# A change to a kernel

A Trainium2 kernel in raw Bass. Each change is traced through the code before it is run; then its result is given, and at the end why.

## The inputs

From the reference program:

~~~python
D_MODEL = 1024
BATCH = 1
SEQ = 256
DEPTH = 1
CONV_A_WIDTH = 512
CONV_A_K = 3
DN_HEADS = 8
DN_DK = 128
DN_DV = 128
DN_CONV_K = 5
CHUNK = 64
DN_QK = DN_HEADS * DN_DK
DN_VW = DN_HEADS * DN_DV
N_BRANCH = 2
D_FF = 2816
N_MOD = 9
EPS = 1e-6
SPLIT_SIZES = (
    CONV_A_WIDTH,
    CONV_A_WIDTH,
    CONV_A_WIDTH,
    2 * DN_QK + DN_VW,
    DN_VW,
    4 * DN_HEADS,
    N_BRANCH * D_MODEL,
)
IN_COLS = sum(SPLIT_SIZES)
SPLIT_OFFSETS = tuple(int(v) for v in np.cumsum(SPLIT_SIZES)[:-1])
DEPTH_2 = 2
N_META = 16
RMS_EPS = 1e-6
D_FF_2 = 4 * D_MODEL
N_EVEN = (DEPTH_2 + 1) // 2
N_ODD = DEPTH_2 // 2
RWKV_HEAD = 64
RWKV_WIDTH = D_MODEL // 2
RWKV_HEADS = RWKV_WIDTH // RWKV_HEAD
DECAY_RANK = 64
ICLR_RANK = 64
GATE_RANK = 128
GN_EPS = RWKV_HEAD * 1e-5
POOL_WIDTH = D_MODEL - RWKV_WIDTH
POOL_WINDOWS = (2, 4, 8, 16)
POOL_GROUPS = len(POOL_WINDOWS)
POOL_GROUP_W = POOL_WIDTH // POOL_GROUPS
EVEN_IN = SHIFT_WIDTH + POOL_WIDTH
DIFF_HEADS = 8
SUBLN_EPS = 1e-5
def setup_inputs(seed=0):
    out = dict(first_inputs(seed))
    for name, value in second_inputs(seed + 1).items():
        if name != "x":
            out[name + "_2"] = value
    return out
def setup_inputs(seed=0):
    import zlib
    import numpy as np
    out = dict(_drawn_inputs(seed))
    spreads = {}
    factors = {'norm_ffn1': 4.367,
     'dn_norm': 35.334,
     'norm_ffn2': 29.41,
     'ev_w_up_2': 2.985,
     'ev_a0_2': 3.246,
     'ev_k_k_2': 102.653,
     'ev_ln_b_2': 3.651,
     'norm_mix': 3.01}
    for name, (base, spread) in spreads.items():
        noise = np.random.default_rng([zlib.crc32(name.encode()), seed]).standard_normal(out[name].shape)
        drawn = base * np.exp(spread * noise) if base else spread * noise
        out[name] = __import__('jax').numpy.asarray(drawn.astype(out[name].dtype))
    for name, factor in factors.items():
        out[name] = (out[name] * factor).astype(out[name].dtype)
    return out
~~~

## The kernel

This version passes the check below. Parts that the changes do not touch are left out, as marked.

~~~python
from contextlib import ExitStack
import numpy as np
import concourse.bass as bass
from concourse import mybir
F32 = mybir.dt.float32
F32R = mybir.dt.float32r
ALU = mybir.AluOpType
ACT = mybir.ActivationFunctionType
AX = mybir.AxisListType
P = 128
D = 1024
DT = D // P
T1 = 256
META = 16
T2 = T1 + META
# ... lines 16 to 19 left out
HEADS = 8
SLAB_K = 8
SLAB_N = 256
RING = 4
# ... lines 24 to 27 left out
LEVELS = 6
# ... lines 29 to 32 left out
RW = 4
# ... lines 34 to 60 left out
    def add(self, sec, between=()):
        sec.r0, sec.s0, sec.o0 = len(self.raw), self.s, self.o
        sec.t0 = self.taken[sec.taker]
# ... lines 64 to 89 left out
        half = w.shape[2] // 2
# ... lines 91 to 100 left out
def by_tiles(name, order):
    def pick(arrays, n, g):
        return tiles_of(arrays[name][0])[:, :, order[n] * SLAB_N:(order[n] + 1) * SLAB_N]
    return pick
# ... lines 105 to 111 stand in the diff
ADA_SLABS, UPFRONT, BESIDE_UP, BESIDE_CA = 36, 8, FF1T, 2
ADA_IN_MIX = (UPFRONT + BESIDE_UP) // 2
ADA_LATE = UPFRONT + BESIDE_UP + BESIDE_CA
# ... lines 115 to 123 left out
    S = {}
    def add(name, pairs, pick, kts=K8, between=(), **kw):
        S[name] = plan.add(Section(name, pairs, kts, pick, **kw), between)
# ... lines 127 to 159 left out
    for r, (sec, n, g) in enumerate(plan.raw):
# ... lines 161 to 164 left out
    half = P // 2
# ... lines 166 to 184 left out
def constants():
# ... lines 186 to 198 left out
    place, cols, at0 = {}, [], 0
# ... lines 200 to 214 left out
def build(nc, t, plan, S, const_cols, place):
    with ExitStack() as ctx:
# ... lines 217 to 226 left out
                def _(sp):
                    nums = sorted(s.num for s in stage_sems)
                    first = nums[0]
                    for a, b in zip(nums, nums[1:] + [None]):
                        if b != a + 1:
                            sp.sem_clear(range(first, a + 1))
                            first = b
# ... lines 234 to 238 left out
        w_hi = sb("w_hi", [P, 2, SLAB_K, SLAB_N], F32R)
        w_lo = sb("w_lo", [P, 2, SLAB_K, SLAB_N], F32R)
# ... lines 241 to 259 left out
        banks = [ctx.enter_context(nc.psum_tensor(f"bank{i}", [P, 512], F32)) for i in range(8)]
        def const(name, rows=P):
            a, b = place[name]
            return cst[0:rows, a:b]
# ... lines 264 to 274 left out
        raw_used = sem("raw_used")
        hi_done = sem("hi_done")
        slab_done = sem("slab_done")
# ... lines 278 to 328 left out
        def following(sec, i, U, u, g, last):
            if g + 1 < sec.g:
                return sec, g + 1, numbers(sec, i, U, u, g + 1)
            if not last:
                return sec, 0, numbers(sec, i, U, u + 1, 0)
            k = order.index(sec) + 1
            return (order[k], 0, numbers(order[k], None, 0, 0, 0)) if k < len(order) else None
        def split_hi(act, nxt):
# ... lines 337 to 339 left out
            kt = sec.kts[g]
# ... lines 341 to 343 left out
        def split_lo(dve, nxt):
            if nxt is None:
                return
            sec, g, (r, r_at, s, s_at, landed) = nxt
            kt = sec.kts[g]
            dve.wait_ge(hi_done, s + 1)
            nc.vector.tensor_tensor(w_lo[:, s_at % 2, 0:kt], raw[:, r_at % RING, 0:kt],
                                    w_hi[:, s_at % 2, 0:kt].bitcast(F32), ALU.subtract).then_inc(raw_used, 1)
# ... lines 352 to 358 left out
        def act_pairs(act, sec, take, peeled=1, ahead=False, whole=True):
# ... lines 360 to 371 left out
        def dve_pairs(dve, sec, take, between=None, ahead=False, whole=True):
# ... lines 373 to 384 left out
        def out_bank(sec, u, j):
            return banks[2 * ((sec.o0 + u) % 2) + j]
# ... lines 387 to 393 stand in the diff
                pe.wait_ge(took[sec.taker], at(i, U, sec.t0 + u + 1))
                if sec.other is not None and (i is None or u < 2):
                    pe.wait_ge(took["act" if sec.taker == "dve" else "dve"], sec.other + min(u + 1, 2))
# ... lines 397 to 402 stand in the diff
                    if lead and lead(u, g):
                        n = lead(u, g)
                        nc.tensor.matmul(banks[5][:, 0:n], w_hi[:, s_at % 2, 0, 0:P], xh[:, 0, 0:n], start=True, stop=True)
                    done = begun if i is None and u == 0 and g == 0 else ()
                    rest = [k for k in range(kt) if k not in done]
# ... lines 408 to 419 left out
                    mm.then_inc(slab_done, 1)
# ... lines 421 to 434 left out
        def dve_ada(dve, blk, b, half, r, r_at, landed, k0=0, k1=KA, odd=stat_odd):
# ... lines 436 to 441 left out
            for k in range(k0, k1):
                src, w = ada_raw[:, r_at % RING, k], c_act[:, KA * half + k:KA * half + k + 1]
                part = odd if k % 2 else even
# ... lines 445 to 483 left out
        class Norm:
# ... lines 485 to 508 left out
            def fold(self, dve, u, sq):
# ... lines 510 to 514 left out
                pair = sq[:, 2 * u - 2:2 * u]
# ... lines 516 to 648 left out
        def joined(x, l, side):
            return x.rearrange("p h (n two b) -> p h n two b", two=2, b=1 << l)[:, :, :, side]
# ... lines 651 to 655 left out
        class Inverse:
# ... lines 657 to 691 left out
            def part(self, x, l, c, side):
# ... lines 693 to 717 left out
            def zero(self, eng, on, l):
                a0 = self.at0
# ... lines 720 to 753 left out
            def begin(self, dve):
                a0, rows = self.at0, slice(0, self.C)
                eye = const("eyes")[rows, 0:self.W][:, None, :].broadcast_to([self.C, self.nh, self.W])
                if a0["yu"]:
                    dve.wait_ge(self.on.yu_ready, a0["yu"])
                    dve.wait_ge(self.on.whole_diag, a0["diag"])
                if not self.first:
                    for c in range(2):
                        nc.vector.tensor_copy(self.x[rows, c, :, 0:self.W], eye)
                        nc.vector.tensor_copy(self.y[rows, c, :, 0:self.W], eye).then_inc(self.on.y_done, 1)
                    return
                half = self.W // 2
                masks = const("levels").rearrange("p (l f n) -> p l f n", l=LEVELS, f=2)
                for c in range(2):
                    y = self.y[rows, c, :, 0:self.W]
                    for r in self.quads:
                        mask = masks[r, 0, self.target, 0:half][:, None, :, None].broadcast_to([self.W, self.nh, half, 1])
                        ins = nc.vector.tensor_tensor(joined(self.y[r, c, :, 0:self.W], 0, self.target), joined(self.a_t[r, c, 0:self.nh, r], 0, self.target), mask, ALU.mult)
                    ins.then_inc(self.on.y_half, 1)
                    nc.vector.tensor_copy(joined(y, 0, self.source), joined(eye, 0, self.source))
                    dve.wait_ge(self.on.y_half, a0["half"] + c + 1)
                    nc.vector.tensor_tensor(joined(y, 0, self.target), joined(eye, 0, self.target), joined(y, 0, self.target), ALU.subtract).then_inc(self.on.y_mid, 1)
# ... lines 776 to 781 stand in the diff
                mask = masks[rows, l, self.flip, 0:half].rearrange("p (n b) -> p n b", b=b)[:, None].broadcast_to([self.C, self.nh, half // b, b])
                for c in range(2):
                    dve.wait_ge(self.on.p_ready, a0["p"] + self.nth(l, c))
                    dve.wait_ge(self.on.p_zero, a0["zero"] + self.nth(l, c))
                    nc.vector.tensor_tensor(joined(self.prod[rows, c, :, 0:self.W], l, self.source), self.by_head(self.p_banks[c], 0, b), mask, ALU.mult).then_inc(self.on.p_done, 1)
            def grow(self, dve, l):
                a0, rows, b = self.at0, slice(0, self.C), 1 << l
                for c in range(2):
                    x, y = self.x[rows, c, :, 0:self.W], self.y[rows, c, :, 0:self.W]
                    part = joined(x, l, self.source)
                    dve.wait_ge(self.on.yu_ready, a0["yu"] + self.nth(l, c))
# ... lines 793 to 797 left out
                    part = joined(y, l, self.target)
                    ins = nc.vector.tensor_tensor(part, part, self.by_head(self.y_banks[c], 0, b), ALU.subtract)
                    if self.turned(l):
                        ins.then_inc(self.on.y_mid, 1)
                        dve.wait_ge(self.on.y_mid, a0["mid"] + 2 * l + c + 1)
                        ins = nc.vector.transpose(x, y)
                    ins.then_inc(self.on.y_done, 1)
# ... lines 805 to 870 left out
        def swiglu(ups, down, gate, norm, then, first=False):
# ... lines 872 to 876 left out
            with ExitStack() as c:
# ... lines 878 to 881 left out
                mid = sb(f"mid{q}", [P, DT, L], c=c)
# ... lines 883 to 886 left out
                with nc.Block() as block:
                    @block.sync
                    def _(sp):
                        if first:
                            opening_sp(sp)
                        load_to(sp, down.r0 + 12 + RING)
                    @block.scalar
                    def _(act):
                        def take(up, n0, i, u, U):
                            n, b = at(i, U, n0 + u), (up.o0 + u) % 2
                            outputs_ready(act, up, i, u, U)
                            nc.scalar.activation(act_out[:, b], out_bank(up, u, 0)[:, 0:L], ACT.Silu).then_inc(gated, 1)
                            taken(act, up, i, u, U)
                            nc.scalar.activation(hid_hi[:, bass.ds(n, 1)], hid[:, b:b + 1], ACT.Copy).then_inc(hid_h, 1)
                        if first:
                            opening_act(act)
                        norm.on_act(act, mid, lambda: split_hi_ahead(act, ups[0]), between_at=5 if first else 0)
                        for up, n0 in zip(ups, first_pair):
                            act_pairs(act, up, lambda i, u, U: take(up, n0, i, u, U), ahead=n0 == 0, whole=up is not ups[-1])
                        split_hi_ahead(act, down)
                        take(ups[-1], first_pair[-1], None, ups[-1].pairs - 1, 0)
                        root_tables(act)
                        def square(i, u, U):
                            taken(act, down, None, u, 0)
                            then.square(act, u, sq)
                        act_pairs(act, down, square, ahead=True)
                    @block.gpsimd
                    def _(pool):
                        def body(i, u, last):
                            n, b = at(i, 2, u), (ups[0].o0 + u) % 2
                            pool.wait_ge(hid_h, n + 1)
                            nc.gpsimd.tensor_tensor(hid_lo[:, bass.ds(n, 1)], hid[:, b:b + 1],
                                                    hid_hi[:, bass.ds(n, 1)].bitcast(F32), ALU.subtract).then_inc(hid_l, 1)
                        each_pair(pool, FF1T, 2, body)
# ... lines 921 to 955 left out
                    def _(pe):
                        def after(i, u, U):
                            blk = (ups[0].ada0 + u) // 2
                            if u % 2:
                                pe_ada(pe, at(i, 2 * U, ups[0].r0 + 2 * u + 1), at(i, U // 2, blk), blk % 2)
                        if first:
                            opening_pe(pe)
                        for up in ups:
                            pe_pairs(pe, up, x1_hi, x1_lo, L, after if up.ada0 else None, norm if up is ups[0] else None, U=4 if up.ada0 else up.pairs,
                                     lead=lambda u, g: (0 if u % 2 or u == 0 else 64) if up.ada0 else (64 if u == 0 else 0), busy=0 if up is not ups[0] else 10 if first else UP_BUSY, busy_bank=5)
                        pe_pairs(pe, down, hid_hi, hid_lo, L, lambda i, u, U: then.total(pe, u - 1, sq) if u else None,
                                 tile_ready=lambda k: pe.wait_ge(hid_l, k + 3))
                        then.total(pe, 3, sq)
# ... lines 969 to 989 left out
        def heads4(bank):
            return bank[:].rearrange("p (h n) -> p h n", h=4)
# ... lines 992 to 1040 left out
        with nc.Block() as block:
            @block.sync
            def _(sp):
                sp.dma_start(w_ba[:], t["w_ba"]).then_inc(small, 16)
                sp.dma_start(heads_row[:], t["heads"]).then_inc(small, 16)
                load_to(sp, S["qkv"].r0 + 12 + RING)
            @block.scalar
            def _(act):
# ... lines 1049 to 1090 left out
                def rows_out(n):
                    act.wait_ge(rows_ready, n + 1)
                    act.wait_ge(end_exp if n in KEYS else kr_done, 1)
                    rows = banks[4 + n % 2][:].rearrange("p (c h n) -> p c h n", c=2, h=2)
# ... lines 1095 to 1286 left out
        a_t = [sb(f"a_t{d}", [P, 2, HEADS, P], c=gdn) for d in range(2)]
# ... lines 1288 to 1300 left out
        STEP_BANKS = {0: ((6, 7),) * 6, 1: ((6, 7), (2, 3), (6, 7), (4, 5), (2, 3), (6, 7))}
# ... lines 1302 to 1304 left out
        with nc.Block() as block:
            @block.sync
            def _(sp):
                load_to(sp, S["gates1"].r0 + 1 + RING)
            @block.tensor
            def _(pe):
                def key_gram(q, bank):
                    c, hh = quarter(q)
                    for k in range(4):
                        kt = kv_t[:, hh + k, c * P:(c + 1) * P]
# ... lines 1315 to 1363 left out
                def step_of(d, n):
                    pair = [banks[b] for b in STEP_BANKS[d][n]]
# ... lines 1366 to 1436 left out
            def _(pool):
                pool.wait_ge(a_done, 4)
                inverse[0].clear(pool)
                inverse[0].on_pool(pool)
                pool.wait_ge(a_done, 8)
                inverse[1].clear(pool)
                inverse[1].on_pool(pool)
# ... lines 1444 to 1609 left out
        yb_hi = sb("yb_hi", [P, HEADS, T1], F32R, fin)
        yb_lo = sb("yb_lo", [P, HEADS, T1], F32R, fin)
# ... lines 1612 to 1615 left out
        z_in, gate_in, z_act, gate_act, yb_done, yb_h, yb_l, m_done, m_h, m_l, tb_done = (
# ... lines 1617 to 1621 left out
        with nc.Block() as block:
            @block.sync
            def _(sp):
                sp.wait_ge(spilled, 16 * 8)
                sp.dma_start(four(zt[:]), stored_tiles(0)).then_inc(z_in, 16)
                sp.dma_start(four(gate[:, 0:DT]), stored_tiles(4)).then_inc(gate_in, 16)
                load_to(sp, S["w_out"].r0 + 4 + RING)
            @block.scalar
            def _(act):
# ... lines 1631 to 1658 left out
                def behind_a(i, u, U):
                    if u == 3:
                        split_hi_ahead(act, S["b_out"])
                    if u in (1, 2):
                        half = u - 1
                        act.wait_ge(yb_done, half + 1)
                        nc.scalar.activation(yb_hi[:, 4 * half:4 * half + 4], o_sum[:, 4 * half:4 * half + 4], ACT.Copy).then_inc(yb_h, 1)
# ... lines 1666 to 1678 left out
            def _(pe):
                def head_sums(i, n, U):
                    pe.wait_ge(on_sq, n + 1)
                    if n >= 2:
                        pe.wait_ge(on_ms, n - 1)
                    out = banks[4 + n % 2][:].rearrange("p (a b) -> p a b", a=2)
                    nc.tensor.matmul(out, const("ones"), osq[:, 2 * (n % 2):2 * (n % 2) + 2], start=True, stop=False)
# ... lines 1686 to 1692 stand in the diff
                norm_ffn2.total(pe, 3, sq_f)
            @block.vector
            def _(dve):
# ... lines 1696 to 1706 left out
                def gated_a(u):
                    outputs_ready(dve, S["a_out"], None, u, 0)
                    dve.wait_ge(gate_act, 1)
                    for j in range(2):
                        k = 2 * u + j
                        ins = nc.vector.tensor_tensor(gate[:, k], gate[:, k], out_bank(S["a_out"], u, j)[:, 0:T1], ALU.mult)
                    ins.then_inc(dve_took, 1)
# ... lines 1714 to 1724 left out
                def low_b(half):
                    hs = slice(4 * half, 4 * half + 4)
                    dve.wait_ge(yb_h, half + 1)
                    nc.vector.tensor_tensor(yb_lo[:, hs], o_sum[:, hs], yb_hi[:, hs].bitcast(F32), ALU.subtract).then_inc(yb_l, 1)
# ... lines 1729 to 1738 stand in the diff
                    outputs_ready(dve, S["b_out"], i, u, U)
                    dve.wait_ge(gate_act, 2)
                    for j in range(2):
                        k = 2 * u + j
                        ins = nc.vector.tensor_tensor(tmp_b[:, u % 2, j], gate[:, DT + k], out_bank(S["b_out"], u, j)[:, 0:T1], ALU.mult)
# ... lines 1744 to 1747 left out
                    nc.vector.tensor_tensor(x1_lo[:, 2 * u:2 * u + 2], merged[:, 2 * u:2 * u + 2], x1_hi[:, 2 * u:2 * u + 2].bitcast(F32), ALU.subtract).then_inc(m_l, 1)
# ... lines 1749 to 1840 left out
        r_t, k_t, v_t = ys[:, 0:4], ys[:, 4:8], ys[:, 8:12]
# ... lines 1842 to 1856 left out
        log_w, log_g, reset, e1, e2, e3, bonus = (sb(n, [P, RW, T2], c=pre) for n in ("log_w", "log_g", "reset", "e1", "e2", "e3", "bonus"))
# ... lines 1858 to 1861 left out
        with nc.Block() as block:
            @block.sync
            def _(sp):
                sp.dma_start(w_up[:], t["ev_ups"][:, 0]).then_inc(q["ev_small"], 16)
                sp.dma_start(g_up[:], t["ev_ups"][:, 1]).then_inc(q["ev_small"], 16)
                load_to(sp, S["ev_u"].r0 + 2 + RING)
            @block.scalar
            def _(act):
# ... lines 1870 to 1905 left out
                def take_u(i, n, U):
                    copy(S["ev_u"], n, SHIFTED + 2 * n)
                    if n == 0:
                        for c in range(3):
                            act.wait_ge(q["vr_mm"], c + 1)
                            C = min(P, T2 - c * P)
# ... lines 1912 to 1917 left out
            def _(dve):
# ... lines 1919 to 1928 left out
                def beside(i, n, U):
# ... lines 1930 to 1943 left out
                    if n == 5:
                        nc.vector.tensor_copy(g_fin[:, :, 0:4], log_g[:, :, 63:T2:64])
                        nc.vector.tensor_copy(g_fin[:, :, 4:5], log_g[:, :, T2 - 1:T2])
                        nc.vector.tensor_tensor(log_w[:], log_g[:], log_w[:], ALU.subtract).then_inc(q["ex"], 1)
# ... lines 1948 to 1953 left out
                    if n == 6:
# ... lines 1955 to 1961 left out
                        ins.then_inc(q["bon"], 1)
# ... lines 1963 to 1968 left out
                link(dve, "dve", nc.vector.tensor_tensor(kk_t[:], kk_t[:], e3[:], ALU.mult))
                link(dve, "dve", nc.vector.scalar_tensor_tensor(out=nb_t[:], in0=kk_t[:], scalar=-1.0, in1=nb_t[:], op0=ALU.mult, op1=ALU.mult))
# ... lines 1971 to 1983 stand in the diff
                    for k in range(RW):
                        ks, out = slice(k * P, (k + 1) * P), banks[4 + k][:, 0:T2]
# ... lines 1986 to 1996 left out
                        if n == 5:
                            pe.wait_ge(q["g_out"], k + 1)
                            pe.wait_ge(q["kk_sq"], 1)
                            nc.tensor.matmul(out, const("halves"), e1[:, k], start=True, stop=True).then_inc(q["kk_sum"], 1)
                def beside_u(i, n, U):
                    if n == 0:
                        pe.wait_ge(q["kk_ms"], 1)
                        pe.wait_ge(q["sh_done"], VAL2 + 1)
                        for c in range(3):
                            C = min(P, T2 - c * P)
# ... lines 2007 to 2017 left out
                pe.wait_ge(act_took, 2 + S["ev_u"].t0 + 1)
# ... lines 2019 to 2021 left out
        rb_at, ak_t, rb_t, rk_t = (sb(n, [P, 2, 2 * RW, P], c=ch) for n in ("rb_at", "ak_t", "rb_t", "rk_t"))
# ... lines 2023 to 2038 left out
        diff, sum_a, sum_b = over_x[:, 0, 0:4], over_x[:, 1, 0:4], over_x[:, 1, 4:8]
        dev = over_hi[:, 0:2 * 512].rearrange("p (c n) -> p c n", c=2)
# ... lines 2041 to 2053 stand in the diff
        POOL_BANKS, POOL_TILES = (6, 7, 2, 3), range(4, 8)
        BEGUN = [(j, k) for j in range(2) for k in POOL_TILES]
        end_cols, end4 = slice(2 * P, T2), lambda x: x.rearrange("p (k n) -> p k n", k=RW)
# ... lines 2057 to 2060 left out
        with nc.Block() as block:
            @block.sync
            def _(sp):
                sp.dma_start(pool_wc[:], t["pool_w"]).then_inc(m["pw"], 16)
            @block.tensor
            def _(pe):
                def gram(x, c, pair):
                    left, right = grams[x]
                    cols, (_, c1) = chunk_cols(c), halves_of(c)
                    for par in range(2):
                        ps = slice(64 * par, 64 * par + 64)
                        for k in range(RW):
                            nc.tensor.matmul(banks[pair[par]][:, k * P:(k + 1) * P], left[ps, k, cols], right[ps, k, cols], start=True, stop=True)
                    for par in range(2):
                        ps = slice(64 * par, 64 * par + 64)
                        for k in range(RW):
                            mm = nc.tensor.matmul(banks[pair[par]][0:64, k * P + 64:(k + 1) * P], hats[c][ps, x % 2, k], right[ps, k, c1], start=True, stop=True)
                        mm.then_inc(m["gr"], 1)
# ... lines 2079 to 2094 left out
                def begin_out(tiles):
                    sec = S["ev_out"]
                    r, _, _, s_at, _ = numbers(sec, None, 0, 0, 0)
# ... lines 2098 to 2107 left out
                def end_sums(n, x):
                    nc.tensor.matmul(banks[7][:, 64 * n:64 * (n + 1)], const("halves"), x, start=True, stop=True).then_inc(m["e_sum"], 1)
                def step_of(c):
                    C, cols = min(P, T2 - c * P), chunk_cols(c)
                    has_state, makes_state = c > 0, c < 2
# ... lines 2113 to 2117 left out
                    if has_state:
                        pe.wait_ge(m["st_out"], c)
                        pe.wait_ge(m["hat2"], 2)
                    for k in range(RW):
                        if has_state:
                            nc.tensor.matmul(banks[0][0:C, k * P:(k + 1) * P], kk_t[:, k, cols], state_bd[:, k], start=True, stop=False, skip_group_check=True)
                        for par in range(2):
                            mm = nc.tensor.matmul(of(banks[0], k, par), head(ak, k, par), of(v_rw[:, c], k, par), start=not has_state, stop=True, skip_group_check=True)
                    mm.then_inc(m["rr"], 1)
                    if makes_state:
# ... lines 2128 to 2134 stand in the diff
                    pe.wait_ge(m["rr_out"], c + 1)
                    for k in range(RW):
                        for par in range(2):
                            mm = nc.tensor.matmul(of(banks[1], k, par), head(inv_c, k, par), of(rhs_r, k, par), start=True, stop=True)
                    mm.then_inc(m["ww"], 1)
# ... lines 2140 to 2143 left out
                    pe.wait_ge(m["ww_out"], c + 1)
                    if makes_state:
                        pe.wait_ge(m["kb_out"], 2 * c + 2)
# ... lines 2147 to 2149 left out
                            mm = nc.tensor.matmul(banks[4][:, ks], rows_kb[c][:, 1, ks], v_rw[:, c, ks], start=False, stop=True)
                        mm.then_inc(m["st"], 1)
                        small.products_y(pe, 2 * c)
# ... lines 2153 to 2160 stand in the diff
                            nc.tensor.matmul(banks[5][:, ks], state_bd[:, k], r_t[:, k, cols], start=True, stop=False, skip_group_check=True)
                            for par in range(2):
                                out = banks[5][64 * par:64 * par + 64, ks]
                                nc.tensor.matmul(out, of(w_r, k, par), head(rb, k, par), start=False, stop=False, skip_group_check=True)
                                mm = nc.tensor.matmul(out, of(v_rw[:, c], k, par), head(rk, k, par), start=False, stop=True, skip_group_check=True)
# ... lines 2166 to 2173 stand in the diff
                    mm.then_inc(m["oo"], 1)
                    if makes_state:
                        small.products_y(pe, 2 * c + 1)
                def idle_slab(bank, times):
                    s = S["ev_out"].s0 % 2
                    keep_busy(w_hi[:, s, 0, 0:P], w_hi[:, s, 1], times, bank)
                cols2 = chunk_cols(2)
                for x, (left, right) in enumerate(grams):
                    for par in range(2):
                        ps = slice(64 * par, 64 * par + 64)
                        for k in range(RW):
# ... lines 2185 to 2207 stand in the diff
                        big.products_y(pe, l)
                big.cross_p(pe)
                rows_of_keys(1)
                big.cross_y(pe)
                pe.wait_ge(m["pw"], 16)
                pe.wait_ge(m["pl"], 1)
                pe.wait_ge(m["gr_out"], 12)
                pool_products(0)
                pe.wait_ge(m["kb_out"], 4)
                pool_products(2)
                big.wait_whole(pe)
# ... lines 2219 to 2223 left out
                pe.wait_ge(m["oo_out"], 3)
# ... lines 2225 to 2230 left out
            def _(pool):
                nc.gpsimd.memset(state_bd[:], 0.0).then_inc(m["bd0"], 1)
                big.zero(pool, nc.gpsimd, 1)
                pool.wait_ge(m["gr_act"], 4)
                pool.wait_ge(big.on.p_zero, 2)
                big.clear(pool)
                for l in range(2, LEVELS):
                    big.zero(pool, nc.gpsimd, l)
            @block.scalar
            def _(act):
                def square(c):
                    C = min(P, T2 - c * P)
# ... lines 2243 to 2246 left out
                def root(c):
                    C = min(P, T2 - c * P)
# ... lines 2249 to 2254 left out
                def outputs(c):
                    C = min(P, T2 - c * P)
# ... lines 2257 to 2284 left out
                act.wait_ge(m["oo"], 3)
                nc.scalar.activation(end_o, banks[5][:, 0:64], ACT.Copy).then_inc(m["oo_out"], 1)
# ... lines 2287 to 2291 left out
                high(1)
            @block.vector
# ... lines 2294 to 2303 stand in the diff
                    f_a, f_b = (g_fin[:, :, 2 * c + x:2 * c + x + 1] for x in range(2))
                    fa, fb = f_a.broadcast_to([P, RW, 64]), f_b.broadcast_to([P, RW, 64])
                    if c:
                        for x in (kk_t[:], r_t):
# ... lines 2308 to 2312 left out
                    ins.then_inc(m["hat2"], 1)
                def windows(part):
# ... lines 2315 to 2352 left out
                def solved(c):
                    C = min(P, T2 - c * P)
                    dve.wait_ge(m["ww"], c + 1)
                    nc.vector.tensor_copy(w_r[0:C], banks[1][0:C]).then_inc(m["ww_out"], 1)
                def right_side(c):
                    C = min(P, T2 - c * P)
                    dve.wait_ge(m["rr"], c + 1)
                    nc.vector.tensor_copy(rhs_r[0:C], banks[0][0:C]).then_inc(m["rr_out"], 1)
                def centred(c):
                    C = min(P, T2 - c * P)
                    dve.wait_ge(m["oo_out"], c + 1)
# ... lines 2364 to 2366 left out
                    nc.vector.tensor_tensor(heads8(dev[0:C, c]), heads8(o_rows[0:C, c]), mean, ALU.subtract).then_inc(m["d2"], 1)
                def variance(c):
                    C = min(P, T2 - c * P)
# ... lines 2370 to 2372 left out
                def normed(c):
                    C = min(P, T2 - c * P)
                    inverse_root(dve, m["y"], c + 1, gn[0:C, 2, c], gn[0:C, 3, c], gn[0:C, 4, c], gn[0:C, 5, c])
                    rstd = gn[0:C, 5, c][:, :, None].broadcast_to([C, HEADS, 64])
                    nc.vector.tensor_tensor(heads8(dev[0:C, c]), heads8(dev[0:C, c]), rstd, ALU.mult).then_inc(m["nrm"], 1)
                for n, x in enumerate((nb_t[:], k_t)):
# ... lines 2379 to 2384 stand in the diff
                    tails = [banks[par][0:TAIL, x * RW * TAIL:(x + 1) * RW * TAIL].rearrange("p (k n) -> p k n", k=RW) for x in range(4)]
# ... lines 2386 to 2394 stand in the diff
                    later(l)
                    if l == 5:
# ... lines 2397 to 2407 stand in the diff
                ins.then_inc(m["g_w"], 1)
                def small_p(l):
                    small.zero(dve, nc.vector, l)
                    small.masked(dve, l)
                for c in range(2):
# ... lines 2413 to 2421 left out
                    else:
                        dve.wait_ge(m["z_hi"], 1)
                        nc.vector.tensor_tensor(x_lo[:, 4:8], z_pool, x_hi[:, 4:8].bitcast(F32), ALU.subtract).then_inc(m["z_lo"], 1)
# ... lines 2425 to 2442 left out
                at0 = scaled(0)
# ... lines 2444 to 2464 left out
        def plain(sec, xh, xl, dst, before=None, norm=None, then=None, L=T2, store=None, begun=()):
            late_then = isinstance(then, LateNorm)
            with ExitStack() as c, nc.Block() as block:
                uid[0] += 1
                tile = lambda name, n=L: sb(f"{name}{uid[0]}", [P, DT, n], c=c)
                mid = tile("mid", before.L if before else L) if before or norm else None
                sq = tile("sq") if norm else None
                @block.sync
                def _(sp):
                    load_to(sp, sec.r0 + sec.pairs * sec.g + RING)
                    if store:
                        store(sp, norm)
# ... lines 2477 to 2500 left out
                def _(dve):
                    if before:
                        before.on_dve(dve, mid)
                    dve_pairs(dve, sec, lambda i, u, U: norm.fold(dve, u, sq) if norm else None)
                    if norm:
                        norm.on_dve(dve, mid)
                @block.tensor
                def _(pe):
                    pe_pairs(pe, sec, xh, xl, L, (lambda i, u, U: norm.total(pe, u - 1, sq) if u else None) if norm else None, before, busy=FIRST_BUSY if before else 0, begun=begun)
                    if norm:
                        norm.total(pe, 3, sq)
                    if then:
                        keep_busy(xh[:, 0, 0:P], xh[:, 1, 0:T1], GAP_BUSY + (LATE_BUSY if late_then else 0))
                    if then and not late_then:
                        for u in range(4):
                            then.total(pe, u, sq)
        def mixer_out(sec, layer, tag, hs, L, xh=x_hi, xl=x_lo, begun=()):
            with ExitStack() as c:
                out = sb(f"mixed{tag}", [P, DT, L], c=c)
                norm, then = Norm(out, L, g_row(layer, 1), add_to=hs, folded=True), LateNorm(hs, L, g_row(layer, 2))
                plain(sec, xh, xl, out, norm=norm, then=then, L=L, begun=begun)
            return then
        def mlp(up, down, layer, before, make_then, hs, L, store=None):
# ... lines 2524 to 2526 left out
            rr = sb(f"late_rr{layer}", [P, L], c=whole)
            norm = Norm(out, L, g_row(layer, 3), add_to=hs, folded=True)
            then = make_then()
            with ExitStack() as c:
# ... lines 2531 to 2535 left out
                mid = over_x[:, 1, :, 0:L]
# ... lines 2537 to 2539 left out
                    def _(sp):
                        load_to(sp, down.r0 + down.pairs * down.g + RING)
                        if store:
                            store(sp, norm)
# ... lines 2544 to 2600 left out
                    def _(pe):
                        def one_total(i, u, U):
                            if i is None and u == 14:
                                before.one_total(pe, squares)
                        pe_pairs(pe, up, *x_of(L), L, one_total, norm=before)
                        pe_pairs(pe, down, hid_hi, hid_lo, L, tile_ready=lambda k: pe.wait_ge(s_lo, 2 + k // 2 + 1))
                        norm.total(pe, 3, squares)
                        if then:
                            keep_busy(hid_hi[:, 0, 0:P], hid_hi[:, 1, 0:T1], GAP_BUSY)
                            for u in range(4):
                                then.total(pe, u, squares)
# ... lines 2612 to 2663 left out
        def target(g, kind, j):
# ... lines 2665 to 2674 left out
            def _(sp):
                sp.dma_start(turning[:], t["turning"]).then_inc(a["turn"], 16)
                sp.dma_start(lam_row[:], t["od_lambda_2"]).then_inc(a["lam"], 16)
                load_to(sp, S["od_out"].r0 + 1 + RING)
# ... lines 2679 to 2878 left out
                    nc.vector.scalar_tensor_tensor(out=both(o_at, g), in0=both(o_at, g), scalar=sub_w[:], in1=art[:, 5], op0=ALU.mult, op1=ALU.mult).then_inc(b_["mid"], 1)
# ... lines 2880 to 3010 left out
    plan, S = make_plan()
    vec = np.zeros((P, len(VECTORS), P), np.float32)
    for v, group in enumerate(VECTORS):
        rows = np.concatenate([given[name].reshape(-1, P) for name, _ in group])
# ... lines 3015 to 3034 left out
~~~

## The check

Each version is built for the chip and then run in the instruction-level simulator with its race detector on. The run must end, and the outputs must be finite and agree with the reference within bounds. A version can fail by a data race, a semaphore race, a deadlock, NaN or inf, wrong values, a read of memory that it has not written, or a refusal by the build. The simulator fills memory that was never written with NaN and refuses most reads of bytes that still belong to an earlier tile.

## Change 1, to the kernel above

~~~diff
--- before.py
+++ after.py
@@ -105,7 +105,7 @@
 EV_ORDER = (6, 2, 3, 0, 1, 4, 5)
 NEEDED = P
 GAP_BUSY, LATE_BUSY, FIRST_BUSY, TAIL_BUSY = 40, 32, 20, 8
-TURN_BUSY, FIRST_TURN_BUSY, HATS_BUSY, STEP_BUSY, END_BUSY, OUT_BUSY, MIX_BUSY = 3, 12, 28, 8, 24, 14, 26
+TURN_BUSY, FIRST_TURN_BUSY, HATS_BUSY, SOLVE_BUSY, STEP_BUSY, END_BUSY, OUT_BUSY, MIX_BUSY = 3, 12, 4, 3, 8, 24, 14, 26
 UP_BUSY, RECURRENT_BUSY = 28, 50
 X_BEFORE = 112
 OPEN_BUSY = (2, 5, 9, 7, 3)
@@ -387,7 +387,7 @@
         def keep_busy(stationary, moving, times, bank=7):
             for _ in range(times):
                 nc.tensor.matmul(banks[bank][:, 0:moving.shape[-1]], stationary, moving, start=True, stop=True)
-        def pe_pairs(pe, sec, xh, xl, L, after=None, norm=None, tile_ready=None, U=2, busy=0, begun=(), by_tiles=False, busy_bank=7, lead=None):
+        def pe_pairs(pe, sec, xh, xl, L, after=None, norm=None, tile_ready=None, U=2, busy=0, begun=(), by_tiles=False, busy_bank=7, lead=None, phases=None):
             if norm:
                 tile_ready = lambda k: norm.wait_tile(pe, k)
             def body(i, u, last):
@@ -397,6 +397,19 @@
                 k0 = 0
                 for g, kt in enumerate(sec.kts):
                     r, r_at, s, s_at, _ = numbers(sec, i, U, u, g)
+                    if phases and i is None and u == 0:
+                        pe.wait_ge(hi_done, s + 1)
+                        for phase, (part, x) in enumerate(((w_hi, xh), (w_hi, xl), (w_lo, xh))):
+                            if phase == 2:
+                                pe.wait_ge(raw_used, r + 1 + RING)
+                            for k in range(kt):
+                                if phase < 2:
+                                    phases[phase](k)
+                                for j in range(2):
+                                    mm = nc.tensor.matmul(out_bank(sec, u, j)[:, 0:L], part[:, s_at % 2, k, j * P:(j + 1) * P], x[:, k, 0:L],
+                                                          start=phase == 0 and k == 0, stop=phase == 2 and k == kt - 1)
+                        mm.then_inc(slab_done, 1)
+                        continue
                     pe.wait_ge(raw_used, r + 1 + RING)
                     if busy and i is None and u == 0 and g == 0:
                         keep_busy(w_hi[:, s_at % 2, 0, 0:P], w_hi[:, s_at % 2, 1], busy, busy_bank)
@@ -776,6 +789,20 @@
                 for c in range(2):
                     dve.wait_ge(self.on.y_mid, a0["mid"] + c + 1)
                     nc.vector.transpose(self.x[rows, c, :, 0:self.W], self.y[rows, c, :, 0:self.W]).then_inc(self.on.y_done, 1)
+            def begin_chunk(self, dve, c):
+                a0, rows, half = self.at0, slice(0, self.C), self.W // 2
+                eye = const("eyes")[rows, 0:self.W][:, None, :].broadcast_to([self.C, self.nh, self.W])
+                masks = const("levels").rearrange("p (l f n) -> p l f n", l=LEVELS, f=2)
+                y = self.y[rows, c, :, 0:self.W]
+                for r in self.quads:
+                    mask = masks[r, 0, self.target, 0:half][:, None, :, None].broadcast_to([self.W, self.nh, half, 1])
+                    ins = nc.vector.tensor_tensor(joined(self.y[r, c, :, 0:self.W], 0, self.target), joined(self.a_t[r, c, 0:self.nh, r], 0, self.target), mask, ALU.mult)
+                ins.then_inc(self.on.y_half, 1)
+                nc.vector.tensor_copy(joined(y, 0, self.source), joined(eye, 0, self.source))
+                dve.wait_ge(self.on.y_half, a0["half"] + c + 1)
+                nc.vector.tensor_tensor(joined(y, 0, self.target), joined(eye, 0, self.target), joined(y, 0, self.target), ALU.subtract).then_inc(self.on.y_mid, 1)
+                dve.wait_ge(self.on.y_mid, a0["mid"] + c + 1)
+                nc.vector.transpose(self.x[rows, c, :, 0:self.W], y).then_inc(self.on.y_done, 1)
             def masked(self, dve, l):
                 half, a0, rows, b = self.W // 2, self.at0, slice(0, self.C), 1 << l
                 masks = const("levels").rearrange("p (l f n) -> p l f n", l=LEVELS, f=2)
@@ -1686,7 +1713,8 @@
                     nc.tensor.matmul(out, const("ones"), qsq[:, 2 * (n % 2):2 * (n % 2) + 2], start=False, stop=True).then_inc(on_sum, 1)
                 pe_pairs(pe, S["gates1"], x1_hi, x1_lo, T1, head_sums)
                 pe_pairs(pe, S["a_out"], ya_hi, ya_lo, T1)
-                pe_pairs(pe, S["b_out"], yb_hi, yb_lo, T1, tile_ready=lambda k: pe.wait_ge(yb_l, k // 4 + 1), by_tiles=True)
+                pe_pairs(pe, S["b_out"], yb_hi, yb_lo, T1, tile_ready=lambda k: None,
+                         phases=(lambda k: pe.wait_ge(yb_h, k // 4 + 1), lambda k: pe.wait_ge(yb_l, k // 4 + 1)))
                 pe_pairs(pe, S["w_out"], x1_hi, x1_lo, T1, lambda i, u, U: norm_ffn2.total(pe, u - 1, sq_f) if u else None,
                          tile_ready=lambda k: pe.wait_ge(m_l, k // 2 + 1), by_tiles=True)
                 keep_busy(x1_hi[:, 0, 0:P], x1_hi[:, 1], OUT_BUSY)
@@ -1729,10 +1757,10 @@
                 a_slab_lo(3)
                 gated_a(1)
                 times_z(1)
+                gated_a(2)
                 low_b(0)
+                low_b(1)
                 split_lo(dve, (S["b_out"], 0, numbers(S["b_out"], None, 0, 0, 0)))
-                low_b(1)
-                gated_a(2)
                 gated_a(3)
                 split_lo_ahead(dve, S["b_out"])
                 def gated_b(i, u, U):
@@ -1971,13 +1999,13 @@
                 dve.wait_ge(q["ex_done"], 3)
                 nc.vector.tensor_tensor(kk_t[:], kk_t[:], log_w[:], ALU.mult)
                 nc.vector.tensor_tensor(nb_t[:], nb_t[:], reset[:], ALU.mult)
-                dve.wait_ge(q["bon"], 1)
-                nc.vector.tensor_tensor(k_t, k_t, reset[:], ALU.mult)
-                nc.vector.tensor_tensor(r_t, r_t, log_g[:], ALU.mult)
-                dve.wait_ge(q["vr_mm"], 3)
-                for k in range(RW):
-                    dve.wait_ge(q["bon_mm"], k + 1)
-                    nc.vector.tensor_tensor(v_t[:, k], v_t[:, k], banks[4 + k][:, 0:T2], ALU.mult)
+            @block.gpsimd
+            def _(pool):
+                pool.wait_ge(q["bon"], 1)
+                pool.wait_ge(q["ex_done"], 1)
+                nc.gpsimd.tensor_tensor(k_t, k_t, reset[:], ALU.mult)
+                pool.wait_ge(q["ex_done"], 2)
+                nc.gpsimd.tensor_tensor(r_t, r_t, log_g[:], ALU.mult)
             @block.tensor
             def _(pe):
                 def beside(i, n, U):
@@ -2041,13 +2069,14 @@
         end_o, end_dev, end_sq, end_ms, end_y, end_tmp, end_root, end_out = (over_hi[:, 2 * 512 + 64 * n:2 * 512 + 64 * (n + 1)] for n in range(8))
         dev2 = over_hi[:, 3 * 512:4 * 512]
         z_pool = over_lo[:, 0:4 * T2].rearrange("p (k n) -> p k n", k=4)
-        names = ("hat", "gr", "gr2", "gr2_out", "gr_act", "gr_out", "hat2", "kb_mm", "kb_out", "rr", "rr_out", "ww", "ww_out", "oo", "oo_out", "st", "st_out", "bd0",
+        names = ("hat", "bonus", "gr", "gr2", "gr2_out", "gr_act", "gr_out", "hat2", "kb_mm", "kb_out", "rr", "rr_out", "ww", "ww_out", "oo", "oo_out", "st", "st_out", "bd0",
                  "pw", "d2", "d2_sq", "ms", "y", "nrm", "tr", "o_done", "pl", "pl_mm", "z_done", "z_hi", "z_lo", "o_hi", "v_b", "g_w",
                  "e_sum", "e_sq", "e_ms", "e_y", "e_done", "e_hi")
         m = {n: sem("c_" + n) for n in names}
         heads8 = lambda x: x.rearrange("p (h n) -> p h n", h=HEADS)
         grams = [(nb_t, kk_t), (k_t, kk_t), (nb_t, r_t), (k_t, r_t)]
         LATER = [(1, 0), (2, 0), (3, 0), (1, 1), (2, 1), (3, 1)]
+        LATER_BANKS = [(2, 3)] + [(6, 7)] * 5
         whole_tail = Chain("tail")
         big = Inverse(rb_at, rinv_x, rinv_y, rprod, rb_at, 2 * RW, P, 0, Chain("rwkv"))
         small = Inverse(rb_at2, rinv_x2, rinv_y2, rprod2, rinv_t2, RW, TAIL, 0, whole_tail, (6, 7), (6, 7))
@@ -2128,7 +2157,7 @@
                         if c == 0:
                             pe.wait_ge(m["z_done"], 2)
                         small.products_p(pe, 2 * c)
-                        idle_slab(1, STEP_BUSY)
+                        idle_slab(1, SOLVE_BUSY)
                     else:
                         begin_out(BEGUN[4:6])
                         small.wait_whole(pe)
@@ -2153,8 +2182,6 @@
                         small.products_p(pe, 2 * c + 1)
                     if c:
                         pe.wait_ge(m["oo_out"], c)
-                    if makes_state:
-                        idle_slab(5, STEP_BUSY)
                     for k in range(RW):
                         if not makes_state:
                             ks = slice(k * TAIL, (k + 1) * TAIL)
@@ -2166,8 +2193,6 @@
                             continue
                         if has_state:
                             nc.tensor.matmul(banks[5][0:C, k * P:(k + 1) * P], r_t[:, k, cols], state_bd[:, k], start=True, stop=False, skip_group_check=True)
-                        if k % 2:
-                            idle_slab(0, 1)
                         for par in range(2):
                             nc.tensor.matmul(of(banks[5], k, par), head(rb, k, par), of(w_r, k, par), start=not has_state, stop=False, skip_group_check=True)
                             mm = nc.tensor.matmul(of(banks[5], k, par), head(rk, k, par), of(v_rw[:, c], k, par), start=False, stop=True, skip_group_check=True)
@@ -2185,23 +2210,22 @@
                             at0 = (x * RW + k) * TAIL
                             mm = nc.tensor.matmul(banks[par][0:TAIL, at0:at0 + TAIL], left[ps, k, cols2], right[ps, k, cols2], start=True, stop=True)
                 mm.then_inc(m["gr2"], 1)
-                for c in range(2):
-                    pe.wait_ge(m["hat"], c + 1)
-                    gram(0, c, ((2, 3), (6, 7))[c])
+                pe.wait_ge(m["hat"], 1)
+                gram(0, 0, (2, 3))
+                pe.wait_ge(m["hat"], 2)
+                pe.wait_ge(m["bonus"], 1)
+                gram(0, 1, (6, 7))
                 for l in range(LEVELS):
                     if l == 0:
                         pe.wait_ge(m["gr2_out"], 2)
-                        pe.wait_ge(m["gr_act"], 4)
-                    if l:
+                        pe.wait_ge(m["gr_act"], 2)
+                        pe.wait_ge(m["hat"], 4)
+                    else:
                         idle_slab(0, TURN_BUSY)
                         big.products_p(pe, l)
-                    if l == 0:
-                        pe.wait_ge(m["hat"], 4)
-                    else:
+                        pe.wait_ge(m["gr_act"], 4)
                         pe.wait_ge(m["gr_out"], 2 * l)
-                    gram(*LATER[l], (6, 7))
-                    if l == 0:
-                        idle_slab(0, 4 * TURN_BUSY)
+                    gram(*LATER[l], LATER_BANKS[l])
                     if l == 5:
                         rows_of_keys(0)
                     if l:
@@ -2294,10 +2318,11 @@
             def _(dve):
                 def later(l):
                     x, c = LATER[l]
+                    pair = LATER_BANKS[l]
                     dst, mask = ((ak_t, "before"), (rb_t, "upto"), (rk_t, "upto"))[x - 1]
                     for par in range(2):
                         dve.wait_ge(m["gr"], 4 + 2 * l + par + 1)
-                        nc.vector.tensor_tensor(dst[:, par, RW * c:RW * c + RW], heads4(banks[6 + par]),
+                        nc.vector.tensor_tensor(dst[:, par, RW * c:RW * c + RW], heads4(banks[pair[par]]),
                                                 const(mask)[:, None, :].broadcast_to([P, RW, P]), ALU.mult).then_inc(m["gr_out"], 1)
                 def rescaled(c):
                     c0, c1 = halves_of(c)
@@ -2379,6 +2404,9 @@
                     for c in range(2):
                         f_a = g_fin[:, :, 2 * c:2 * c + 1].broadcast_to([P, RW, 64])
                         nc.vector.tensor_tensor(hats[c][:, n], x[:, :, halves_of(c)[0]], f_a, ALU.mult).then_inc(m["hat"], 1)
+                for k in range(RW):
+                    ins = nc.vector.tensor_tensor(v_t[:, k], v_t[:, k], banks[4 + k][:, 0:T2], ALU.mult)
+                ins.then_inc(m["bonus"], 1)
                 small.begin(dve)
                 dve.wait_ge(m["gr2"], 1)
                 for par in range(2):
@@ -2386,9 +2414,9 @@
                     for x, (dst, mask) in enumerate(((ak_t2, "before"), (rb_t2, "upto"), (rk_t2, "upto")), 1):
                         nc.vector.tensor_tensor(dst[:, par], tails[x], const(mask)[0:TAIL, 0:TAIL][:, None, :].broadcast_to([TAIL, RW, TAIL]), ALU.mult)
                     nc.vector.tensor_scalar(rb_at2[:, par], tails[0], -1.0, None, ALU.mult).then_inc(m["gr2_out"], 1)
-                split_lo(dve, following(S["ev_u"], None, 2, 1, 0, True))
-                dve.wait_ge(m["gr_act"], 4)
-                big.begin(dve)
+                for c in range(2):
+                    dve.wait_ge(m["gr_act"], 2 * c + 2)
+                    big.begin_chunk(dve, c)
                 for l in range(LEVELS):
                     if l:
                         big.masked(dve, l)
@@ -2397,11 +2425,14 @@
                         rescaled(1)
                     if l:
                         big.grow(dve, l)
-                    if l < 4:
+                    if l < 3:
                         windows(l)
+                    if l == 3:
+                        split_lo(dve, following(S["ev_u"], None, 2, 1, 0, True))
                     if l == 4:
                         rescaled(0)
                 big.crossed(dve)
+                windows(3)
                 dve.wait_ge(m["v_b"], 1)
                 for k in range(RW):
                     ins = nc.vector.tensor_scalar(gate_t[:, k], gate_t[:, k], col("ev_ln_w_2", k), None, ALU.mult)
~~~

### Trace

1. The hunks, in order.
 - Constants: `HATS_BUSY` 28 to 4, and `SOLVE_BUSY` 3 is added. Eight names meet eight values.
 - `pe_pairs`: gains `phases`, a three-pass order for the first pair, touching `hi_done`, `raw_used`, `slab_done`, `w_hi`, `w_lo` and the out banks.
 - `begin_chunk`: one chunk of `begin`, on `y_half`, `y_mid`, `y_done`.
 - `b_out` call: uses phases on `yb_h` and `yb_l`, with `by_tiles` dropped.
 - DVE: `gated_a(2)` goes ahead of `low_b(0)`, and `split_lo` behind `low_b(1)`.
 - Rwkv preparation: the `k_t` and `r_t` products move to gpsimd, and the `v_t` product leaves the block.
 - Next block: `bonus` and `LATER_BANKS` are added, and idle matmuls are cut.
 - PE waits: `gr_act` 2 at l=0 and 4 at l≥1, with the first later gram in banks 2,3.
 - DVE: the `v_t` product is added, `begin_chunk` replaces `begin`, and `split_lo` and `windows(3)` move later.

2. Phases, b_out pair 0. Is every operand ready? Phase 0 waits `hi_done >= s + 1`, the same count that `split_lo` uses for that slab, then `yb_h >= k // 4 + 1`: 1 for k=0..3, 2 for k=4..7. ACT increments it after writing heads 0..3 and then 4..7. Phase 1 waits `yb_l` 1 and 2, from `low_b(0)` and `low_b(1)`. Phase 2 waits `raw_used >= r + 1 + RING`, the normal path's wait, before reading `w_lo`. Starts are k=0 of phase 0 for j=0 and 1, which are separate banks; stops are k=7 of phase 2. That is 24 products per bank, one group each. `slab_done` rises once. `continue` skips an advance of `k0`, harmless if the section has one group, as eight heads under the default `K8` suggest; the b_out `add` line is left out. Each phase takes hi·hi, hi·lo, lo·hi, so the sum is the same three-term split.

3. May DVE write `w_lo` while phases 0 and 1 run? They read only `w_hi`, `yb_hi` and `yb_lo`. The slot's previous slab is two back, and `hi_done` of this slab should imply it is finished, though the ACT wait is in left-out lines. This ordering is the one split_lo already rests on. Later pairs take the ordinary order with `tile_ready` returning None, after pair 0 on the same PE queue has waited `yb_l` 2.

4. Could the new DVE order stop? `gated_a(2)` needs a_out pair 2. PE needs for it the banks of pair 0, released by `gated_a(0)`, and its low slab. `a_slab_lo(3)` and `gated_a(1)` precede it. Nothing in pair 2 asks for `low_b` or the b_out split. `low_b(1)` waits `yb_h` 2, which ACT gives at u=2 after `yb_done` 2, from DVE's earlier `times_z(1)`. The b_out split waits `hi_done` of that slab. b_out pair 0 waits the take of a_out pair 2, which now comes earlier. No cycle appears.

5. Gpsimd products: operands `k_t`, `reset`, `r_t`, `log_g` are SBUF tiles, so the engine may read them; PSUM is not touched. `bon` 1 comes from DVE after the n=6 products, so the old readings of k_t and r_t are finished. Do `ex_done` 1 and 2 stand for `reset` and `log_g`? The exps' lines are left out. `reset` holds the inverse decay and must be formed before `log_g` is overwritten by its own exponential, while `log_w` waits `ex`; the order reset, log_g, log_w fits. DVE's remaining `nb_t` product only reads `reset`. DVE in this block touches neither k_t nor r_t after `bon`, in the printed lines. Each core keeps to its own partitions and the two products share no data.

6. The removed `v_t` product carried waits `vr_mm` 3 and `bon_mm` 1..4. It now runs in the following `nc.Block`, behind the end of the preceding block, where those PE instructions and the reads of `v_t` have finished. It reads banks 4..7. Who overwrites them first? PE runs tails in banks 0 and 1, `gram(0, 0, (2, 3))`, then waits `bonus` 1 before `gram(0, 1, (6, 7))`. Banks 4 and 5 come after further PE instructions on the same queue. The place of `HATS_BUSY` is left out; in the old code banks 4..7 were still being read by DVE in that block too, so a filler there needed banks 0..3, which matches its neighbour `act_took` wait.

7. Does another engine read `v_t` before `bonus`? The producer of `v_b` is in left-out lines. Printed gpsimd code does not touch it. If DVE forms it in its windows, it comes behind DVE's wait for `gr_act` 4, which ACT raises only after `gr` 4, and PE raises that only after `bonus` 1. If ACT forms it after copying the grams, ACT has waited `gr` 4, which PE raises only after `bonus` 1. An ACT access ahead of those copies would be unordered. This stays the weakest place.

8. Gram banks. `gr` counts 1,2 for gram(0,0), 3,4 for gram(0,1), 5,6 for LATER[0]. At l=0 PE waits `gr_act` 2, the two halves of chunk 0, so banks 2,3 have been read. `hat` 4 covers `hats[0]` at index 1. DVE `later(0)` waits 5 and 6 and reads `banks[pair[par]]`, i.e. 2,3. At l=1 PE waits `gr_act` 4 and `gr_out` 2, then writes 6,7; l=5 waits `gr_out` 10. Does `products_p(1)`, before `gr_out` 2, write 2,3? The default banks of `big` are left out. `rows_of_keys(0)` appears at l=5, and `pool_products(2)` on banks 2,3 waits only `kb_out` 4, so 2,3 look like key banks, apart from the solver's.

9. `begin_chunk`: c=0 raises `y_half`, `y_mid`, `y_done` to 1, c=1 to 2; old totals were the same. The skipped `yu_ready` and `whole_diag` waits apply only when `a0["yu"]` is nonzero, and Chain("rwkv") is fresh. `big.begin` read `a_t` after its `gr_act` wait, so `first` holds and the eye-only branch is not lost. PE's `products_p(1)` reads chunk 1 of `rb_at` without its own `gr_act` 4; that chunk's `y_done` 2 comes from DVE behind `gr_act` 4, which orders it. ACT needs `gr` 4, PE needs `bonus`, DVE gives it before waiting: no cycle.

10. `split_lo` at l=3: its first reader is `begin_out`, printed only in `step_of`, after the crosses; the block's SP does no slab load. `windows(3)` after `big.crossed`: PE waits `pl` only after `big.cross_y`, so `crossed` can finish. Removed idle matmuls only wrote banks about to be started anew, and carried no increment.

11. Weighing: no fault is established by the printed lines. The riskiest new access is the in-block `v_t` product from banks 4..7, closed on the bank side by `pe.wait_ge(m["bonus"], 1)` before the gram in 6,7. What remains open is the unseen `v_b` writer and the solver's banks, either of which would be a data race. The forecast is a pass.

Verdict before the run: it passes the check (chance of passing: 77 in 100).

### Result

The version read memory that it had not written, or went out of bounds.

~~~text
RuntimeError: Attempt to read data for sbuf tensor rb_at (id: 109) accessed memory that's potentially conflicting with
  - mid_e (line 218, 
~~~

## Trying a fix

The message, cut after `line 218, `, says a read of `rb_at` (id 109) met bytes still held by the earlier tile `mid_e`; 218 belongs to the `mid_e` line. `rb_at` is `[P, 2, 2 * RW, P]`. As `later` shows for its sister tiles, dimension 1 is parity and chunk c occupies heads `RW * c:RW * c + RW`. The added `begin_chunk` indexes dimension 1 with c and reads all `nh` = 8 heads. After `gr_act` 2, likely both parities of chunk 0 only, its first call therefore reads chunk 1's unwritten heads. Step 9 equated the indices. A repair must start four heads of both parities per call. `y_done` must also wait for whole parities, since products likely consume them so. Waiting for `gr_act` 4 first would discard the early start.

~~~diff
--- before.py
+++ after.py
@@ -791,17 +791,25 @@
                     nc.vector.transpose(self.x[rows, c, :, 0:self.W], self.y[rows, c, :, 0:self.W]).then_inc(self.on.y_done, 1)
             def begin_chunk(self, dve, c):
-                a0, rows, half = self.at0, slice(0, self.C), self.W // 2
-                eye = const("eyes")[rows, 0:self.W][:, None, :].broadcast_to([self.C, self.nh, self.W])
+                a0, rows, half, nh = self.at0, slice(0, self.C), self.W // 2, self.nh // 2
+                hs = slice(nh * c, nh * c + nh)
+                eye = const("eyes")[rows, 0:self.W][:, None, :].broadcast_to([self.C, nh, self.W])
                 masks = const("levels").rearrange("p (l f n) -> p l f n", l=LEVELS, f=2)
-                y = self.y[rows, c, :, 0:self.W]
-                for r in self.quads:
-                    mask = masks[r, 0, self.target, 0:half][:, None, :, None].broadcast_to([self.W, self.nh, half, 1])
-                    ins = nc.vector.tensor_tensor(joined(self.y[r, c, :, 0:self.W], 0, self.target), joined(self.a_t[r, c, 0:self.nh, r], 0, self.target), mask, ALU.mult)
+                ys = [self.y[rows, par, hs, 0:self.W] for par in range(2)]
+                for par in range(2):
+                    for r in self.quads:
+                        mask = masks[r, 0, self.target, 0:half][:, None, :, None].broadcast_to([self.W, nh, half, 1])
+                        ins = nc.vector.tensor_tensor(joined(self.y[r, par, hs, 0:self.W], 0, self.target), joined(self.a_t[r, par, hs, r], 0, self.target), mask, ALU.mult)
                 ins.then_inc(self.on.y_half, 1)
-                nc.vector.tensor_copy(joined(y, 0, self.source), joined(eye, 0, self.source))
+                for y in ys:
+                    nc.vector.tensor_copy(joined(y, 0, self.source), joined(eye, 0, self.source))
                 dve.wait_ge(self.on.y_half, a0["half"] + c + 1)
-                nc.vector.tensor_tensor(joined(y, 0, self.target), joined(eye, 0, self.target), joined(y, 0, self.target), ALU.subtract).then_inc(self.on.y_mid, 1)
+                for y in ys:
+                    ins = nc.vector.tensor_tensor(joined(y, 0, self.target), joined(eye, 0, self.target), joined(y, 0, self.target), ALU.subtract)
+                ins.then_inc(self.on.y_mid, 1)
                 dve.wait_ge(self.on.y_mid, a0["mid"] + c + 1)
-                nc.vector.transpose(self.x[rows, c, :, 0:self.W], y).then_inc(self.on.y_done, 1)
+                for par, y in enumerate(ys):
+                    ins = nc.vector.transpose(self.x[rows, par, hs, 0:self.W], y)
+                    if c == 1:
+                        ins.then_inc(self.on.y_done, 1)
             def masked(self, dve, l):
                 half, a0, rows, b = self.W // 2, self.at0, slice(0, self.C), 1 << l
~~~

Call 0 now reads only heads 0 to 3, and call 1 reads heads 4 to 7 behind `gr_act` 4. `y_half` and `y_mid` still total 2. `y_done` reaches 1 and 2 only in call 1, when a parity is complete in both chunks, so its old counts keep their meaning. The copy order behind `gr_act` is left out, and the solver's banks or the `v_b` writer may hide a second fault. A pass is more likely than not. Chance of passing: 73 in 100.

The patched version passed the check.

The run confirms that the early reads of `rb_at` are gone; it was not made on a chip. The patch cures the fault and keeps the early start on chunk 0, though `y_done` 1 now comes in call 1. "A repair must start four heads of both parities per call" is too strong: the parity calls could stay, with a larger `gr_act` wait in the caller. The copy order and the `y_done` consumers were guessed from left-out lines.

## Why change 1 failed

The rule comes from the code: a read must be ordered after every compute instruction's write into its slice, for instance by a wait of its own, through another engine's wait, by an explicit drain of the engine's own work, or by the end of a block between them. Before the change, `dve.wait_ge(m["gr_act"], 4)` stood ahead of `big.begin(dve)` and covered both parities of both chunks.

A chip could be harmed: no printed wait orders the first call's Vector read behind the writes of chunk 1, whose lines are left out, and the Trainium skill's architecture page calls unsynced access to the same memory a real hazard. Stale values could enter `y`.

The trace in hindsight. Step 9 went wrong. It counted `y_half`, `y_mid` and `y_done`, and never set `gr_act` 2 against the slice `self.a_t[r, c, 0:self.nh, r]`. The argument `2 * RW` in `big = Inverse(...)`, with the slice `RW * c:RW * c + RW` in `later`, pointed to a slice that spans both chunks; the constructor is left out. Step 8 even had the needed fact, that `gr_act` 2 means both halves of chunk 0.

The same misreading spoils step 9's remark on `products_p(1)`: there `y_done` 2 marks parity 1 of all eight heads, not chunk 1. Its ordering argument covers a product that waits for 2; it does not settle one for parity 0 that waits for 1. Step 9's "no cycle" stands: `bonus` is raised before the wait.

Step 11 named the `v_t` product as the riskiest access; the patched version keeps it, along with the bank choices. The wait with a smaller count was riskier and was not listed, so its list of what remained open was incomplete and its forecast of a pass was wrong.

To carry over. When one full wait is split into a smaller count per loop trip, write out the exact slice each trip reads, axis by axis from the tile's shape, and list which increments cover it. A loop variable named for a chunk may index another axis.
